# A change to a kernel

A Trainium2 kernel in Tile. Each change is traced through the code before it is run; then its result is given, and at the end why.

## The inputs

From the reference program:

~~~python
D_MODEL = 1024
BATCH = 1
SEQ = 256
DEPTH = 1
SSD_EXPAND = 2
SSD_D_INNER = SSD_EXPAND * D_MODEL
SSD_HEAD_DIM = 64
SSD_HEADS = SSD_D_INNER // SSD_HEAD_DIM
SSD_GROUPS = 4
SSD_HEADS_PER_GROUP = SSD_HEADS // SSD_GROUPS
SSD_STATE = 128
SSD_CONV = 4
SSD_CHUNK = 128
SSD_CONV_CH = SSD_D_INNER + 2 * SSD_GROUPS * SSD_STATE
SSD_DT_MIN = 0.001
SSD_DT_MAX = 0.1
DA_HEAD_DIM = 64
DA_HEADS = D_MODEL // (2 * DA_HEAD_DIM)
DA_V_DIM = 2 * DA_HEAD_DIM
DA_WIDTH = DA_HEADS * 2 * DA_HEAD_DIM
Q_BLOCK = 128
N_BRANCH = 2
D_FF = 2816
EPS = 1e-6
IN_SIZES = [SSD_D_INNER, SSD_CONV_CH, SSD_HEADS, DA_WIDTH, DA_WIDTH, DA_WIDTH, N_BRANCH * D_MODEL]
D_IN_PROJ = sum(IN_SIZES)
IN_SPLITS = np.cumsum(IN_SIZES)[:-1].tolist()
kernel_name = "hybrid_ssd_diffattn_macaron_block"
~~~

The reference program's inputs, by name, type and shape:

~~~text
x: float32 [1, 256, 1024]
ffn1_pre_g: float32 [1, 1024]
ffn1_w_gate: float32 [1, 1024, 2816]
ffn1_w_up: float32 [1, 1024, 2816]
ffn1_w_down: float32 [1, 2816, 1024]
ffn1_post_g: float32 [1, 1024]
mix_pre_g: float32 [1, 1024]
w_in: float32 [1, 1024, 10272]
gate_b: float32 [1, 2048]
ssd_conv_w: float32 [1, 4, 3072]
ssd_conv_b: float32 [1, 3072]
ssd_dt_bias: float32 [1, 32]
ssd_A_log: float32 [1, 32]
ssd_D: float32 [1, 32]
ssd_norm_g: float32 [1, 2048]
ssd_w_branch: float32 [1, 2048, 1024]
da_lambda_q1: float32 [1, 64]
da_lambda_k1: float32 [1, 64]
da_lambda_q2: float32 [1, 64]
da_lambda_k2: float32 [1, 64]
da_subln_g: float32 [1, 128]
da_w_branch: float32 [1, 1024, 1024]
w_out: float32 [1, 1024, 1024]
mix_post_g: float32 [1, 1024]
ffn2_pre_g: float32 [1, 1024]
ffn2_w_gate: float32 [1, 1024, 2816]
ffn2_w_up: float32 [1, 1024, 2816]
ffn2_w_down: float32 [1, 2816, 1024]
ffn2_post_g: float32 [1, 1024]
~~~

## The kernel

This version passes the check below. Parts that the changes do not touch are left out, as marked.

~~~python
from contextlib import ExitStack
import concourse.bass as bass
import concourse.tile as tile
from concourse import mybir
from concourse._compat import with_exitstack
F32 = mybir.dt.float32
F32R = mybir.dt.float32r
AF = mybir.ActivationFunctionType
ALU = mybir.AluOpType
AX = mybir.AxisListType
SILU = "silu_and_others"
EXP_LN = "natural_log_exp_and_others"
SIGMOID = "sigmoid_and_others"
P = 128
T = 256
D = 1024
FF = 2816
KD = D // P
EPS = 1e-6
H_SSD = 32
H_ATT = 8
NEG = -1e30
# ... lines 23 to 25 left out
RAW_BUFS = 3
AHEAD = 3
WARM = 6
FILL = 8
TAIL = 3
BG_US = 2.8
@with_exitstack
def tile_hybrid_layer(ctx: ExitStack, tc: tile.TileContext, x, ffn1_pre_g, ffn1_w_gate, ffn1_w_up,
# ... lines 34 to 38 left out
    const = ctx.enter_context(tc.tile_pool(name="const", bufs=1))
    sb = ctx.enter_context(tc.tile_pool(name="sb", bufs=1))
    ps = ctx.enter_context(tc.tile_pool(name="ps", bufs=1, space=bass.MemoryType.PSUM))
    dram = ctx.enter_context(tc.tile_pool(name="dram", bufs=1, space=bass.MemoryType.DRAM))
    def k4(shape, name, dt=F32):
        return sb.tile(shape, dt, tag="k4", name=name, bufs=K4_BUFS)
    def k3(shape, name, dt=F32):
        return sb.tile(shape, dt, tag="k3", name=name, bufs=K3_BUFS)
    def k2(shape, name, dt=F32):
        return sb.tile(shape, dt, tag="k2", name=name, bufs=K2_BUFS)
    def jk(shape, name):
        return sb.tile(shape, F32, tag="jk", name=name, bufs=2)
    def tiny(n, name):
        return sb.tile([P, n], F32, tag=f"tiny{n}", name=name, bufs=10)
    def pj(name):
        return ps.tile([P, 512], F32, tag="pj", name=name, bufs=3)
    def pjt(name):
        return pj(name).rearrange("p (m t) -> p m t", m=2)
    def bg(shape, name):
        return ps.tile(shape, F32, tag="bg", name=name, bufs=5)
    chunks = []
    def t_chunk(w, k0, c0):
        chunks.append((w[k0:k0 + D, c0:c0 + T].rearrange("(j p) c -> p j c", p=P), [P, KD, T]))
    def s_chunk(w, k0, c0):
        chunks.append((w[k0:k0 + 512, c0:c0 + 512].rearrange("(j p) c -> p j c", p=P), [P, 4, 512]))
    def n_chunk(w, k0):
        chunks.append((w[k0:k0 + 2 * P, :].rearrange("(j p) c -> p j c", p=P), [P, 2, D]))
    w_in2 = w_in[0]
    Z0, XS0, B0, C0, DT0, Q0, KK0, V0, G0 = 0, 2048, 4096, 4608, 5120, 5152, 6176, 7200, 8224
    def ffn_chunks(wg, wu, wd):
        for w in (wg, wu):
            for k0 in (0, 512):
                s_chunk(w[0], k0, 0)
        for j in range(2, FF // T):
            t_chunk(wg[0], 0, j * T)
            t_chunk(wu[0], 0, j * T)
        for j in range(FF // T):
            n_chunk(wd[0], j * T)
    ffn_chunks(ffn1_w_gate, ffn1_w_up, ffn1_w_down)
    for c in range(2):
        for k0 in (0, 512):
# ... lines 80 to 101 left out
    def load_to(n):
        while len(raws) < min(n, len(chunks)):
            i = len(raws)
            src, shape = chunks[i]
            r = sb.tile(shape, F32, tag="raw", name=f"raw{i}", bufs=RAW_BUFS)
            nj = shape[1] // 4 if i == 0 else shape[1] // 2 if i < 4 else shape[1]
            for j in range(0, shape[1], nj):
                nc.sync.dma_start(r[:, j:j + nj, :], src[:, j:j + nj, :])
            raws.append(r)
    def split_steps(ahead=True):
        i = len(splits)
        load_to(i + 1)
# ... lines 114 to 131 left out
    def split_to(n):
        while len(splits) < min(n, len(chunks)):
            for _ in split_steps():
                pass
    def take(ahead=AHEAD):
        i = taken[0]
        taken[0] += 1
        split_to(i + ahead)
        his, los = splits[i]
        splits[i] = None
        nj = chunks[i][1][1] // 2
        return (lambda j: his[j // nj][:, j % nj, :], lambda j: los[j // nj][:, j % nj, :])
    def split(hi, lo, src):
        nc.scalar.copy(hi, src)
        nc.vector.tensor_sub(lo, src, hi.bitcast(F32))
    def mm_t(acc, w, act, k0=0, first=True, last=True):
        (wh, wl), (ah, al, _) = w, act
        acc = acc if isinstance(acc, list) else [acc[:, m, :] for m in range(2)]
        for m in range(2):
            cs = slice(m * P, (m + 1) * P)
            for j in range(KD):
                nc.tensor.matmul(acc[m], wh(j)[:, cs], ah(k0 + j), start=first and j == 0, stop=False)
                nc.tensor.matmul(acc[m], wh(j)[:, cs], al(k0 + j), start=False, stop=False)
            for j in range(KD):
                nc.tensor.matmul(acc[m], wl(j)[:, cs], ah(k0 + j), start=False,
                                 stop=last and j == KD - 1)
    def mm_w(dst, name, w, act):
        (wh, wl), (ah, _, ahl) = w, act
        for m in range(2):
            acc = pj(f"{name}{m}")
            cs = slice(m * P, (m + 1) * P)
            for j in range(KD):
                if j:
                    nc.tensor.matmul(acc[:, :T], wl(j)[:, cs], ah(j), start=False, stop=False)
                nc.tensor.matmul(acc, wh(j)[:, cs], ahl(j), start=j == 0, stop=j == KD - 1)
                if not j:
                    nc.tensor.matmul(acc[:, :T], wl(j)[:, cs], ah(j), start=False, stop=False)
            nc.scalar.copy(dst[:, m, :], acc[:, T:])
            nc.vector.tensor_tensor(dst[:, m, :], acc[:, :T], dst[:, m, :], ALU.add)
    def mm_nat(acc, w, act, k0, first, last, late):
        (wh, wl), (ah, al) = w, act
        pairs = [(ah, wh), (al, wh), (ah, wl)] if late == "w" else [(ah, wh), (ah, wl), (al, wh)]
        terms = [(p, j) for j in range(4) for p in pairs[:2]] if late == "w" else \
            [(p, j) for p in pairs[:2] for j in range(4)]
        terms += [(pairs[2], j) for j in range(4)]
        for i, ((a, b), j) in enumerate(terms):
            nc.tensor.matmul(acc, a(k0 + j), b(j), start=first and i == 0, stop=last and i == 11)
    act_since, act_fence = [], [None]
    order = mybir.DependencyInfo(mybir.DependencyClass.NoSync, mybir.DependencyReason.DATA)
    def act_table(name):
        f = nc.scalar.preload_act_table_set(name)
        for prev in act_since:
            tc.add_manual_dep(f.ins, prev, order, reason="activation table")
        act_since.clear()
        act_fence[0] = f.ins.name
    def act(*args, **kw):
        a = nc.scalar.activation(*args, **kw)
        if act_fence[0] is not None:
            tc.add_manual_dep(a.ins, act_fence[0], order, reason="activation table")
        act_since.append(a.ins.name)
    order_of = [ExitStack()]
    def own_order(*engines):
        order_of[0].enter_context(tc.manual_schedule(engines=set(engines)))
    def free_order():
        order_of[0].close()
    PE, ACT, DVE, SP = (e.engine for e in (nc.tensor, nc.scalar, nc.vector, nc.sync))
    own_order(PE, ACT, DVE, SP)
    stage_a = const.tile([P, P], F32, name="stage_a")
    stage_b = const.tile([P, P], F32, name="stage_b")
    stage_f = const.tile([KD, P], F32, name="stage_f")
    nc.scalar.dma_start(stage_f, ffn1_pre_g[0].rearrange("(c p) -> c p", p=P))
    h = const.tile([P, 2, D], F32, name="h")
# ... lines 204 to 210 left out
    ident = const.tile([P, P], F32, name="ident")
    nc.gpsimd.memset(ident, 1.0)
    nc.gpsimd.affine_select(out=ident, in_=ident, compare_op=ALU.is_equal, fill=0.0, base=0,
                            pattern=[[-1, P]], channel_multiplier=1)
    eps_c = const.tile([P, 1], F32, name="eps_c")
    nc.gpsimd.memset(eps_c, EPS)
    nhalf = const.tile([P, 1], F32, name="nhalf")
    nc.gpsimd.memset(nhalf, -0.5)
    ones = const.tile([P, P], F32, name="ones")
    nc.gpsimd.memset(ones, 1.0)
    pw = bg([P, P], "warm")
    def warm(n):
        for i in range(n):
            nc.tensor.matmul(pw, ident, ident, start=True, stop=True)
    warm(WARM)
    cols_f = const.tile([P, KD], F32, name="cols_f")
    pt = bg([P, KD], "pt_cols_f")
    nc.tensor.transpose(pt, stage_f, ident[:KD, :KD])
    nc.vector.tensor_copy(cols_f, pt)
    cols_a = const.tile([P, P], F32, name="cols_a")
# ... lines 231 to 240 left out
    def new_u(tag):
        for i in range(2):
            uT[i] = sb.tile([P, 4, 2, T], F32R, tag="u8", name=f"u{i}_{tag}", bufs=2)
    act_u = (lambda j: uT[j // 4][:, j % 4, 0, :], lambda j: uT[j // 4][:, j % 4, 1, :],
             lambda j: uT[j // 4][:, j % 4, :, :])
    uh, ul, _ = act_u
    def sum_sq(ss, src, fold, name):
        junk = jk([P, 512], name)
        nc.scalar.activation(junk, src, AF.Square, scale=(fold / D) ** 0.5, accum_out=ss)
    def rstd_of(ss, fold, name):
        r = tiny(1, name)
        nc.gpsimd.tensor_scalar(r, ss[:, 0:1], ss[:, 1:2], fold * EPS, ALU.add, ALU.add)
        f = nc.gpsimd.tensor_tensor(r, r, nhalf, ALU.pow)
        last_pool[0] = f.ins
        return r
    last_pool = [None]
    def turn(b, q, src, g, to, name):
        pu = bg([P, 4, P], f"pu_{name}{b}{q}")
        for i in range(4):
            nc.tensor.transpose(pu[:, i, :], src[:, i * P:(i + 1) * P], ident)
        hi, lo = to(q)
        for i in range(4):
            nc.scalar.activation(hi[:, i, :], pu[:, i, :], AF.Identity, scale=g(q * 4 + i))
        for i in range(4):
            nc.vector.scalar_tensor_tensor(lo[:, i, :], pu[:, i, :], g(q * 4 + i), hi[:, i, :].bitcast(F32),
                                           ALU.mult, ALU.subtract)
        return pu
    def in_u(b):
        bs = slice(b * P, (b + 1) * P)
        return lambda q: (uT[q][:, :, 0, bs], uT[q][:, :, 1, bs])
    def of_block(to):
        parts = [to(q) for q in range(2)]
        return lambda j: parts[j // 4][0][:, j % 4, :], lambda j: parts[j // 4][1][:, j % 4, :]
    def rms(b, tag, eng=None):
        ss = tiny(2, f"ss_{tag}{b}")
        for q in range(2):
            src = h[:, b, halves[q]]
            if eng is nc.vector:
                nc.vector.scalar_tensor_tensor(jk([P, 512], f"sq_{tag}{b}{q}"), src, 1.0 / D, src, ALU.mult,
                                               ALU.mult, accum_out=ss[:, q:q + 1])
            else:
                sum_sq(ss[:, q:q + 1], src, 1.0, f"sq_{tag}{b}{q}")
        return rstd_of(ss, 1.0, f"r_{tag}{b}")
    def unit(b, q, r, tag, eng):
        un = k2([P, 512], f"un_{tag}{b}{q}")
        eng.tensor_scalar(un, h[:, b, halves[q]], r, None, ALU.mult)
        return un
    def diag(r, tag):
        dr = k2([P, P], f"dr_{tag}")
        last_pool[0] = nc.gpsimd.tensor_scalar(dr, ident, r, None, ALU.mult).ins
        return dr
    def rescaled(pus, r, g, tag, dr):
        dr = diag(r, tag) if dr is None else dr
        rb = bg([P, P], f"rb_{tag}")
        nc.tensor.matmul(rb, ones, dr, start=True, stop=True)
# ... lines 296 to 304 left out
        return out
    def set_u(us):
        for q in range(2):
            split(*in_u(0)(q), us[q])
    def post_norm(b, acc, pg, fold, tag):
        ss = tiny(2, f"sp_{tag}{b}")
        og = []
        for q in range(2):
            sum_sq(ss[:, q:q + 1], acc[q], fold, f"jp_{tag}{b}{q}")
            og.append(k2([P, 512], f"og_{tag}{b}{q}"))
            nc.vector.tensor_tensor(og[q], acc[q], pg[:, halves[q]], ALU.mult)
        r = rstd_of(ss, fold, f"rp_{tag}{b}")
        for q in range(2):
            hq = h[:, b, halves[q]]
            nc.vector.scalar_tensor_tensor(hq, og[q], r, hq, ALU.mult, ALU.add)
    def load_gain(v, name):
        pg = k4([P, D], name)
        nc.gpsimd.dma_start(pg, v[0].partition_broadcast(P))
        return pg
    def mm_n(acc, acts, ready, turned):
        n = len(acts) // 2
        held = []
        def one(i, w, parts):
            wh, wl = w
            for kt in range(2):
                ah, al = acts[2 * i + kt]
                for b, qs in parts:
                    ts = slice(b * P, (b + 1) * P)
                    for x_, w_ in ((ah, wh), (al, wh), (ah, wl)):
                        for q in qs:
                            nc.tensor.matmul(acc[b][q], x_[:, ts], w_(kt)[:, halves[q]],
                                             start=i == 0 and kt == 0 and x_ is ah and w_ is wh,
                                             stop=i == n - 1 and kt == 1 and w_ is wl)
# ... lines 338 to 355 left out
    class Norm:
        def __init__(self, tag, g):
            self.tag, self.g, self.pus = tag, g, []
            new_u(tag)
            self.to0 = in_u(0)
            self.dr = None
            self.left = []
        def block0(self):
            for q in range(2):
                self.turn0(q)
            self.r0 = rms(0, self.tag)
        def turn0(self, q):
            self.pus.append(turn(0, q, h[:, 0, halves[q]], self.g, self.to0, self.tag))
        def unit1(self, engs=(nc.vector, nc.vector)):
            r = rms(1, self.tag)
            self.un = [unit(1, q, r, self.tag, engs[q]) for q in range(2)]
        def turn1(self, q):
            turn(1, q, self.un[q], self.g, in_u(1), self.tag)
# ... lines 374 to 388 left out
        def turns1(self):
            for q in range(2):
                self.turn1(q)
        def settle(self):
            for f in self.left:
                f()
            self.left.clear()
        def rescale(self):
            set_u(rescaled(self.pus, self.r0, self.g, self.tag, self.dr))
    def ffn(post_v, tag, norm, ready, turned, then, at, ws=None, **kw):
        gu = []
        gh = k4([P, 4, T], f"gh_{tag}0", F32R)
# ... lines 401 to 403 left out
        def evict(b, i, acc, r):
            if i == 0:
                sgs.append(k2([P, 512], f"sg_{tag}b{b}"))
                act(sgs[b], acc, AF.Silu, scale=1.0 if r is None else r)
            elif r is None:
                nc.vector.tensor_tensor(sgs[b], acc, sgs[b], ALU.mult)
            else:
                nc.vector.scalar_tensor_tensor(sgs[b], acc, r, sgs[b], ALU.mult, ALU.mult)
        def back(b):
            bs = slice(b * P, (b + 1) * P)
            pt_ = bg([P, 4, P], f"pt_{tag}{b}")
            for m in range(4):
                nc.tensor.transpose(pt_[:, m, :], sgs[b][:, m * P:(m + 1) * P], ident)
            split(gh[:, :, bs], gl[:, :, bs], pt_)
        norm.products(ws or [take(1) for _ in range(4)], evict,
                      {n: [f if f else lambda: back(0) for f in fs] for n, fs in at.items()}, **kw)
# ... lines 420 to 436 left out
        acc = [[bg([P, 512], f"acc_{tag}{b}{q}") for q in range(2)] for b in range(2)]
        def done(b):
            post_norm(b, acc[b], pg, 4.0, tag)
            ready(b)
        mm_n(acc, gu, done, turned)
    norm = Norm("f1", lambda j: cols_f[:, j:j + 1])
    raw_u = [k4([P, 4, 2, P], f"raw_u{q}", F32R) for q in range(2)]
    norm.to0 = lambda q: (raw_u[q][:, :, 0, :], raw_u[q][:, :, 1, :])
    norm.r0 = rms(0, "f1")
    r1 = rms(1, "f1", nc.vector)
    norm.un = [unit(1, q, r1, "f1", nc.gpsimd) for q in range(2)]
    norm.dr = diag(norm.r0, "f1")
# ... lines 449 to 454 left out
    def gains():
        after_start.append(last_pool[0])
        with tc.issue_after(after_start[0]):
            for row, n, v in gain_rows:
                nc.gpsimd.dma_start(stage_a[row:row + n, :], v[0].rearrange("(c p) -> c p", p=P))
        pt = bg([P, P], "pt_cols")
        nc.tensor.transpose(pt[:, :n_a], stage_a[:n_a, :], ident[:n_a, :n_a])
        nc.vector.tensor_copy(cols_a[:, :n_a], pt[:, :n_a])
    after_start = []
    def next_norm(tag, name):
        g = lambda j: cols_a[:, col[name] + j:col[name] + j + 1]
        made = []
        def ready(b):
            if b == 0:
                made.append(Norm(tag, g))
            else:
                made[0].unit1()
        return made, ready, lambda: made[0].block0()
# ... lines 473 to 478 left out
    norm = made[0]
# ... lines 480 to 482 left out
    dsk = const.tile([P, 2], F32, name="dsk")
# ... lines 484 to 486 left out
    cols_b = const.tile([P, 112], F32, name="cols_b")
    pt = bg([P, P], "pt_cols_b")
    nc.tensor.transpose(pt[:, :112], stage_b[:112, :], ident[:112, :112])
    nc.vector.tensor_copy(cols_b, pt[:, :112])
    m3 = const.tile([P, 3, P], F32, name="m3")
    nc.gpsimd.memset(m3, 1.0)
    for i in range(2):
        nc.gpsimd.affine_select(out=m3[:, i, :], in_=m3[:, i, :], compare_op=ALU.is_ge, fill=0.0, base=0,
                                pattern=[[1, P]], channel_multiplier=-1)
    tri = m3[:, 0, :]
    after_m = const.tile([P, P], F32, name="after_m")
    nc.gpsimd.memset(after_m, 1.0)
    nc.gpsimd.affine_select(out=after_m, in_=after_m, compare_op=ALU.is_gt, fill=0.0, base=0,
                            pattern=[[-1, P]], channel_multiplier=1)
    dneg = const.tile([P, 3 * P], F32, name="dneg")
    for o, n, off in ((0, P, 0), (P, T, P)):
        v = dneg[:, o:o + n]
        nc.gpsimd.iota(v, pattern=[[1, n]], base=-off, channel_multiplier=-1,
                       allow_small_or_imprecise_dtypes=True)
        nc.gpsimd.affine_select(out=v, in_=v, compare_op=ALU.is_ge, fill=NEG, base=off,
                                pattern=[[-1, n]], channel_multiplier=1)
    dtb = const.tile([P, H_SSD], F32, name="dtb")
    nc.gpsimd.dma_start(dtb, ssd_dt_bias[0].partition_broadcast(P))
    aexp = const.tile([P, H_SSD], F32, name="aexp")
    nc.gpsimd.dma_start(aexp, ssd_A_log[0].partition_broadcast(P))
    lv = const.tile([P, 4, 64], F32, name="lv")
# ... lines 513 to 515 left out
    vt = [k4([P, 2, 512], f"v{b}") for b in range(2)]
    def evict_v(b, c, acc, r):
        if r is None:
            nc.scalar.copy(vt[c][:, b, :], acc)
        else:
            nc.scalar.activation(vt[c][:, b, :], acc, AF.Identity, scale=r)
    norm.products([take(1) for _ in range(4)], evict_v,
                  {3: [norm.turns1], 5: [norm.settle, norm.rescale]})
# ... lines 524 to 528 left out
    g8 = const.tile([P, 1], F32, name="g8")
# ... lines 530 to 541 left out
    dx = const.tile(shp, F32, name="dx")
    nc.vector.tensor_tensor(dx, ptd, dtb.unsqueeze(1).to_broadcast(shp), ALU.add)
    e = const.tile(shp, F32, name="dte")
    w2 = const.tile(shp, F32, name="dtw2")
    pol = const.tile(shp, F32, name="dtp")
    dt = const.tile(shp, F32, name="dt")
    act_table(EXP_LN)
    lp = const.tile([P, 2, 64], F32, name="lp")
    lvv = lv.rearrange("p (a b) d -> p a b d", b=2)
    tc.keep_in_program_order(nc.vector.tensor_tensor(lp, lvv[:, :, 0, :], lvv[:, :, 1, :], ALU.mult))
    ld = const.tile([P, 2], F32, name="ld")
    nc.vector.tensor_reduce(ld, lp, AX.X, ALU.add)
    act(ld, ld, AF.Exp)
    nlam = const.tile([P, 1], F32, name="nlam")
# ... lines 556 to 559 left out
    act(e, e, AF.Exp, scale=-1.0)
# ... lines 561 to 568 left out
    nc.vector.scalar_tensor_tensor(pol, pol, 1.0, e, ALU.add, ALU.mult)
    nc.vector.tensor_scalar(dx, dx, 0.0, None, ALU.max)
    nc.vector.scalar_tensor_tensor(dt, pol, 2.0, dx, ALU.mult, ALU.add)
    av = const.tile(shp, F32, name="av")
    nc.vector.scalar_tensor_tensor(av, dt, -1.0, aexp.unsqueeze(1).to_broadcast(shp), ALU.mult, ALU.mult)
    pac = bg([P, 512], "pac")
    for b in range(2):
        nc.tensor.matmul(pac[:H_SSD, b * P:(b + 1) * P], av[:, b, :], tri, start=True, stop=True)
    nc.tensor.matmul(pac[:, 256:288], tri, av[:, 0, :], start=True, stop=True)
    nc.tensor.matmul(pac[:, 288:320], tri, av[:, 1, :], start=True, stop=True)
    nc.tensor.matmul(pac[:, 320:352], after_m, av[:, 0, :], start=True, stop=True)
    acT = k2([H_SSD, T], "acT")
    nc.scalar.copy(acT, pac[:H_SSD, :T])
    acs = const.tile([P, 3, H_SSD], F32, name="acs")
    nc.scalar.copy(acs, pac[:, 256:352].rearrange("p (a h) -> p a h", a=3))
    acd = dram.tile([H_SSD, T], F32, name="acd")
    nc.gpsimd.dma_start(acd, acT)
    cw = lambda k, c: cols_b[:, k * 24 + c:k * 24 + c + 1]
    def conv(acc, c0, dst):
        for m in range(2):
            c = c0 + m
            nc.scalar.activation(dst[:, m, :], acc[:, m, :], AF.Identity, scale=cw(3, c),
                                 bias=cols_a[:, col["cb"] + c:col["cb"] + c + 1])
            for s in (1, 2, 3):
                nc.vector.scalar_tensor_tensor(dst[:, m, s:], acc[:, m, :T - s], cw(3 - s, c), dst[:, m, s:],
                                               ALU.mult, ALU.add)
        act(dst, dst, AF.Silu)
# ... lines 596 to 598 left out
        acc = pjt(f"pbc{i}")
# ... lines 600 to 603 left out
    cbm = [cbm2[g // 2][:, g % 2, :] for g in range(4)]
    def cb_work():
        for g in range(4):
            pc = bg([P, 3 * P], f"pcb{g}")
            nc.tensor.matmul(pc[:, P:], bT[:, g, :P], cT[:, g, :], start=True, stop=True)
            nc.tensor.matmul(pc[:, :P], bT[:, g, P:], cT[:, g, P:], start=True, stop=True)
            nc.vector.tensor_tensor(cbm[g], pc, m3.rearrange("p a b -> p (a b)"), ALU.mult)
            yield 0.5
    xs = [None] * 4
    sz = [None] * 4
    yh = [None] * 4
    yl = [None] * 4
    def ssd_work(groups):
        for g in groups:
            X = k4([P, 2, 512], f"X{g}")
            for b in range(2):
                px = bg([P, 4, P], f"px{g}{b}")
                for c in range(4):
                    nc.tensor.transpose(px[:, c, :], xs[g][:, c, b * P:(b + 1) * P], ident)
                nc.vector.tensor_tensor(
                    X[:, b, :].rearrange("p (e q) -> p e q", q=64),
                    px.rearrange("p c (e q) -> p (c e) q", q=64),
                    dt[:, b, g * 8:(g + 1) * 8].unsqueeze(2).to_broadcast([P, 8, 64]), ALU.mult)
                yield 0.6
            for hf in range(2):
                acb = k4([P, 4, T], f"acb{g}{hf}")
                r0 = g * 8 + hf * 4
                nc.gpsimd.dma_start(acb, acd[r0:r0 + 4, :].partition_broadcast(P))
                py = bg([P, 2, T], f"py{g}{hf}")
                for pr in range(2):
                    E = k3([P, 2, 3 * P], f"E{g}{hf}{pr}")
                    for i in range(2):
                        hd = r0 + pr * 2 + i
                        lh = pr * 2 + i
                        nc.vector.tensor_scalar(E[:, i, :P], acb[:, lh, P:], acs[:, 1, hd:hd + 1], 0.0,
                                                ALU.subtract, ALU.min)
                        nc.vector.tensor_scalar(E[:, i, P:T], acb[:, lh, :P], acs[:, 0, hd:hd + 1], 0.0,
                                                ALU.subtract, ALU.min)
                        act(E[:, i, T:], acb[:, lh, P:], AF.Exp, bias=acs[:, 2, hd:hd + 1])
                    act(E[:, :, :T], E[:, :, :T], AF.Exp)
                    nc.vector.tensor_tensor(E, E, cbm[g].unsqueeze(1).to_broadcast([P, 2, 3 * P]), ALU.mult)
                    c = hf * 2 + pr
                    for i in range(2):
                        xc = slice(c * P + i * 64, c * P + (i + 1) * 64)
                        os = slice(i * 64, (i + 1) * 64)
                        nc.tensor.matmul(py[os, pr, :], X[:, 0, xc], E[:, i, P:], start=True, stop=False)
                        nc.tensor.matmul(py[os, pr, P:], X[:, 1, xc], E[:, i, :P], start=False, stop=True)
                    dc = 96 + g * 4 + c
                    nc.vector.scalar_tensor_tensor(xs[g][:, c, :], xs[g][:, c, :], cols_b[:, dc:dc + 1],
                                                   py[:, pr, :], ALU.mult, ALU.add)
                    yield 1.8
    def ssd_norm(groups):
        for g in groups:
            nc.vector.tensor_tensor(xs[g], xs[g], sz[g], ALU.mult)
            yield 1.1
            sq = k4([P, 4, T], f"sqy{g}")
            nc.scalar.activation(sq, xs[g], AF.Square)
            nc.vector.tensor_tensor(sq[:, 0:2, :], sq[:, 0:2, :], sq[:, 2:4, :], ALU.add)
            nc.vector.tensor_tensor(sq[:, 0, :], sq[:, 0, :], sq[:, 1, :], ALU.add)
            pn = bg([P, T], f"pn{g}")
            nc.tensor.matmul(pn, ones, sq[:, 0, :], start=True, stop=True)
            rs = sq[:, 1, :]
            act(rs, pn, AF.Ln, scale=1.0 / 512, bias=eps_c)
            act(rs, rs, AF.Exp, scale=-0.5)
            yield 1.0
            for c in range(4):
                n = col["ng"] + g * 4 + c
                nc.vector.scalar_tensor_tensor(xs[g][:, c, :], xs[g][:, c, :], cols_a[:, n:n + 1], rs,
                                               ALU.mult, ALU.mult)
            yh[g] = k4([P, 4, T], f"yh{g}", F32R)
            yl[g] = k4([P, 4, T], f"yl{g}", F32R)
            split(yh[g], yl[g], xs[g])
            xs[g] = sz[g] = None
            yield 2.6
    qT = [None] * 2
    kT = [None] * 2
    oh = [None] * 2
    ol = [None] * 2
    def att_work():
        for hp in range(4):
            po = bg([P, 2, T], f"po{hp}")
            for i in range(2):
                hd = hp * 2 + i
                qh = qT[hd // 4][:, hd % 4, :]
                kh = kT[hd // 4][:, hd % 4, :]
                s = k3([P, 2, 3 * P], f"s{hd}")
                for m in range(2):
                    ms = slice(m * 64, (m + 1) * 64)
                    psc = bg([P, 3 * P], f"psc{hd}{m}")
                    nc.tensor.matmul(psc[:, :P], qh[ms, :P], kh[ms, :P], start=True, stop=True)
                    nc.tensor.matmul(psc[:, P:], qh[ms, P:], kh[ms, :], start=True, stop=True)
                    nc.vector.scalar_tensor_tensor(s[:, m, :], dneg, 2.0 ** -(hd + 1), psc, ALU.mult, ALU.add)
                yield 0.9
                nm = tiny(6, f"nm{hd}")
                nmv = nm.rearrange("p (m b) -> p m b", b=3)
                nc.vector.tensor_reduce(nm, s.rearrange("p m (b k) -> p (m b) k", k=P), AX.X, ALU.max,
                                        negate=True)
                nc.vector.tensor_tensor(nmv[:, :, 1], nmv[:, :, 1], nmv[:, :, 2], ALU.min)
                sm = tiny(4, f"sm{hd}")
                smv = sm.rearrange("p (m b) -> p m b", b=2)
                blk = (slice(0, P), slice(P, 3 * P))
                for m in range(2):
                    for qb in range(2):
                        act(s[:, m, blk[qb]], s[:, m, blk[qb]], AF.Exp, bias=nmv[:, m, qb:qb + 1],
                            accum_out=smv[:, m, qb:qb + 1])
                yield 1.0
                nc.vector.reciprocal(sm, sm)
                nc.vector.tensor_scalar(smv[:, 1, :], smv[:, 1, :], nlam, None, ALU.mult)
                for qb in range(2):
                    s0 = s[:, 0, blk[qb]]
                    nc.vector.tensor_scalar(s0, s0, smv[:, 0, qb:qb + 1], None, ALU.mult)
                    nc.vector.scalar_tensor_tensor(s0, s[:, 1, blk[qb]], smv[:, 1, qb:qb + 1], s0, ALU.mult,
                                                   ALU.add)
                pa = bg([P, 3 * P], f"pa{hd}")
                for i3 in range(3):
                    nc.tensor.transpose(pa[:, i3 * P:(i3 + 1) * P], s[:, 0, i3 * P:(i3 + 1) * P], ident)
                yield 1.3
                aT = k2([P, 3 * P], f"aT{hd}")
                nc.scalar.copy(aT, pa)
                hs = slice((hd % 4) * P, (hd % 4 + 1) * P)
                vh = vt[hd // 4]
                nc.tensor.matmul(po[:, i, :], vh[:, 0, hs], aT[:, :T], start=True, stop=False)
                nc.tensor.matmul(po[:, i, P:], vh[:, 1, hs], aT[:, T:], start=False, stop=True)
            sq = k2([P, 2, T], f"sqo{hp}")
            nc.scalar.activation(sq, po, AF.Square)
            pn = bg([P, 2, T], f"pno{hp}")
            nc.tensor.matmul(pn.rearrange("p a b -> p (a b)"), ones, sq.rearrange("p a b -> p (a b)"),
                             start=True, stop=True)
            act(sq, pn, AF.Ln, scale=1.0 / P, bias=eps_c)
            act(sq, sq, AF.Exp, scale=-0.5)
            nc.vector.scalar_tensor_tensor(sq, po, g8, sq, ALU.mult, ALU.mult)
            if hp % 2 == 0:
                oh[hp // 2] = k4([P, 4, T], f"oh{hp}", F32R)
                ol[hp // 2] = k4([P, 4, T], f"ol{hp}", F32R)
            o = (hp % 2) * 2
            split(oh[hp // 2][:, o:o + 2, :], ol[hp // 2][:, o:o + 2, :], sq)
            yield 1.3
    class Background:
        def __init__(self):
            self.q, self.due = [], 0.0
        def add(self, g):
            self.q.append(g)
        def run(self, us):
            self.due += us
            while self.due > 0 and self.q:
                try:
                    self.due -= next(self.q[0])
                except StopIteration:
                    self.q.pop(0)
            if not self.q:
                self.due = 0.0
        def drain(self):
            self.run(10 ** 6)
    back = Background()
# ... lines 758 to 779 left out
    for c in range(4):
# ... lines 781 to 784 left out
        acc = pjt(f"pq{c}")
# ... lines 786 to 788 left out
        acc = pjt(f"pk{c}")
        mm_t(acc, take(), act_u)
        nc.scalar.copy(kT[c // 2][:, o:o + 2, :], acc)
        back.run(BG_US)
    back.add(att_work())
    def gates(half):
        tiles = []
        for c in range(4):
            if c % 2 == 0:
                tiles.append(k4([P, 4, T], f"gt{half}{c}"))
            acc = pjt(f"pgt{half}{c}")
            mm_t(acc, take(), act_u)
            for m in range(2):
                n = col["gb"] + half * 8 + c * 2 + m
                nc.scalar.activation(tiles[-1][:, (c % 2) * 2 + m, :], acc[:, m, :], AF.Identity,
                                     bias=cols_a[:, n:n + 1])
            back.run(BG_US)
        return tiles
    gt0, gt1 = gates(0), gates(1)
    act_table(SIGMOID)
    for t in gt0 + gt1:
        act(t, t, AF.Sigmoid)
    act_table(EXP_LN)
    while yl[3] is None:
        back.run(0.1)
    act_y = (lambda j: yh[j // 4][:, j % 4, :], lambda j: yl[j // 4][:, j % 4, :], None)
    for c in range(4):
        acc = [pj(f"pws{c}{m}")[:, :T] for m in range(2)]
        mm_t(acc, take(), act_y, 0, True, False)
        back.run(BG_US)
        mm_t(acc, take(), act_y, KD, False, True)
# ... lines 820 to 822 left out
        back.run(BG_US)
    del act_y
    yh = yl = None
    back.drain()
    act_table(SILU)
    act_o = (lambda j: oh[j // 4][:, j % 4, :], lambda j: ol[j // 4][:, j % 4, :], None)
    mg = []
    for c in range(4):
        acc = pjt(f"pwd{c}")
# ... lines 832 to 842 left out
    acc = [[bg([P, 512], f"acc_mx{b}{q}") for q in range(2)] for b in range(2)]
    made, ready, turned = next_norm("f2", "f2")
    def mixed(b):
        post_norm(b, acc[b], pg, 1.0, "mxp")
        ready(b)
    mm_n(acc, mg, mixed, turned)
    ov = out[0].rearrange("(b p) d -> p b d", p=P)
    def store(b):
        for q, eng in enumerate((nc.sync, nc.scalar)):
            eng.dma_start(ov[:, b, halves[q]], h[:, b, halves[q]])
    norm = made[0]
# ... lines 854 to 856 left out
_INS = ['x', 'ffn1_pre_g', 'ffn1_w_gate', 'ffn1_w_up', 'ffn1_w_down', 'ffn1_post_g', 'mix_pre_g', 'w_in',
# ... lines 858 to 861 left out
_OUTS = [((1, 256, 1024), 'float32')]
def kernel(**inputs):
# ... lines 864 to 870 left out
    for name in _INS:
        a = _np.ascontiguousarray(inputs[name])
        arrays[f"in_{name}_dram"] = a
        args.append(nc.dram_tensor(f"in_{name}_dram", a.shape, _mybir.dt.from_np(a.dtype), kind="ExternalInput").ap())
    for i, (shape, dtype) in enumerate(_OUTS):
        dt = _mybir.dt.from_np(_np.dtype(dtype))
        args.append(nc.dram_tensor(f"out_{i}_dram", shape, dt, kind="ExternalOutput").ap())
# ... lines 878 to 883 left out
~~~

## The check

Each version is built for the chip and then run in the instruction-level simulator with its race detector on. The run must end, and the outputs must be finite and agree with the reference within bounds. A version can fail by a data race, a semaphore race, a deadlock, NaN or inf, wrong values, a read of memory that it has not written, or a refusal by the build. The simulator fills memory that was never written with NaN and refuses most reads of bytes that still belong to an earlier tile. Tile gives a tile its slot at its first write; tiles of one tag take their slots in the order in which the code first writes them, while other ready work may be reordered; a deadlock over slots is found when the kernel is built.

## Change 1, to the kernel above

~~~diff
--- before.py
+++ after.py
@@ -144,7 +144,7 @@
     def split(hi, lo, src):
         nc.scalar.copy(hi, src)
         nc.vector.tensor_sub(lo, src, hi.bitcast(F32))
-    def mm_t(acc, w, act, k0=0, first=True, last=True):
+    def mm_t(acc, w, act, k0=0, first=True, last=True, slot=None):
         (wh, wl), (ah, al, _) = w, act
         acc = acc if isinstance(acc, list) else [acc[:, m, :] for m in range(2)]
         for m in range(2):
@@ -155,6 +155,8 @@
             for j in range(KD):
                 nc.tensor.matmul(acc[m], wl(j)[:, cs], ah(k0 + j), start=False,
                                  stop=last and j == KD - 1)
+            if slot and m == 0:
+                slot()
     def mm_w(dst, name, w, act):
         (wh, wl), (ah, _, ahl) = w, act
         for m in range(2):
@@ -189,11 +191,14 @@
         if act_fence[0] is not None:
             tc.add_manual_dep(a.ins, act_fence[0], order, reason="activation table")
         act_since.append(a.ins.name)
-    order_of = [ExitStack()]
+    order_of, ordered = [ExitStack()], [False]
     def own_order(*engines):
-        order_of[0].enter_context(tc.manual_schedule(engines=set(engines)))
+        if not ordered[0]:
+            order_of[0].enter_context(tc.manual_schedule(engines=set(engines)))
+            ordered[0] = True
     def free_order():
         order_of[0].close()
+        ordered[0] = False
     PE, ACT, DVE, SP = (e.engine for e in (nc.tensor, nc.scalar, nc.vector, nc.sync))
     own_order(PE, ACT, DVE, SP)
     stage_a = const.tile([P, P], F32, name="stage_a")
@@ -494,10 +499,6 @@
         nc.gpsimd.affine_select(out=m3[:, i, :], in_=m3[:, i, :], compare_op=ALU.is_ge, fill=0.0, base=0,
                                 pattern=[[1, P]], channel_multiplier=-1)
     tri = m3[:, 0, :]
-    after_m = const.tile([P, P], F32, name="after_m")
-    nc.gpsimd.memset(after_m, 1.0)
-    nc.gpsimd.affine_select(out=after_m, in_=after_m, compare_op=ALU.is_gt, fill=0.0, base=0,
-                            pattern=[[-1, P]], channel_multiplier=1)
     dneg = const.tile([P, 3 * P], F32, name="dneg")
     for o, n, off in ((0, P, 0), (P, T, P)):
         v = dneg[:, o:o + n]
@@ -572,16 +573,17 @@
     av = const.tile(shp, F32, name="av")
     nc.vector.scalar_tensor_tensor(av, dt, -1.0, aexp.unsqueeze(1).to_broadcast(shp), ALU.mult, ALU.mult)
     pac = bg([P, 512], "pac")
-    for b in range(2):
-        nc.tensor.matmul(pac[:H_SSD, b * P:(b + 1) * P], av[:, b, :], tri, start=True, stop=True)
-    nc.tensor.matmul(pac[:, 256:288], tri, av[:, 0, :], start=True, stop=True)
-    nc.tensor.matmul(pac[:, 288:320], tri, av[:, 1, :], start=True, stop=True)
-    nc.tensor.matmul(pac[:, 320:352], after_m, av[:, 0, :], start=True, stop=True)
-    acT = k2([H_SSD, T], "acT")
-    nc.scalar.copy(acT, pac[:H_SSD, :T])
-    acs = const.tile([P, 3, H_SSD], F32, name="acs")
-    nc.scalar.copy(acs, pac[:, 256:352].rearrange("p (a h) -> p a h", a=3))
-    acd = dram.tile([H_SSD, T], F32, name="acd")
+    nc.tensor.matmul(pac[:H_SSD, :P], av[:, 0, :], tri, start=True, stop=True)
+    nc.tensor.matmul(pac[:H_SSD, P:T], av[:, 1, :], tri, start=True, stop=False)
+    nc.tensor.matmul(pac[:H_SSD, P:T], av[:, 0, :], ones, start=False, stop=True)
+    nc.tensor.matmul(pac[:H_SSD, T:3 * P], av[:, 1, :], tri, start=True, stop=True)
+    nc.tensor.matmul(pac[:, 384:416], tri, av[:, 0, :], start=True, stop=True)
+    nc.tensor.matmul(pac[:, 416:448], tri, av[:, 1, :], start=True, stop=True)
+    acT = k2([H_SSD, 3 * P], "acT")
+    nc.scalar.copy(acT, pac[:H_SSD, :3 * P])
+    nacs = const.tile([P, 2, H_SSD], F32, name="nacs")
+    nc.scalar.activation(nacs, pac[:, 384:448].rearrange("p (a h) -> p a h", a=2), AF.Copy, scale=-1.0)
+    acd = dram.tile([H_SSD, 3 * P], F32, name="acd")
     nc.gpsimd.dma_start(acd, acT)
     cw = lambda k, c: cols_b[:, k * 24 + c:k * 24 + c + 1]
     def conv(acc, c0, dst):
@@ -613,7 +615,12 @@
     sz = [None] * 4
     yh = [None] * 4
     yl = [None] * 4
+    decays = {}
+    def load_decays(r0):
+        decays[r0] = k4([P, 2, 3 * P], f"acb{r0}")
+        nc.gpsimd.dma_start(decays[r0], acd[r0:r0 + 2, :].partition_broadcast(P))
     def ssd_work(groups):
+        load_decays(0)
         for g in groups:
             X = k4([P, 2, 512], f"X{g}")
             for b in range(2):
@@ -626,23 +633,19 @@
                     dt[:, b, g * 8:(g + 1) * 8].unsqueeze(2).to_broadcast([P, 8, 64]), ALU.mult)
                 yield 0.6
             for hf in range(2):
-                acb = k4([P, 4, T], f"acb{g}{hf}")
-                r0 = g * 8 + hf * 4
-                nc.gpsimd.dma_start(acb, acd[r0:r0 + 4, :].partition_broadcast(P))
                 py = bg([P, 2, T], f"py{g}{hf}")
                 for pr in range(2):
+                    c = hf * 2 + pr
+                    r0 = g * 8 + c * 2
+                    acb = decays.pop(r0)
+                    if r0 + 2 < H_SSD:
+                        load_decays(r0 + 2)
                     E = k3([P, 2, 3 * P], f"E{g}{hf}{pr}")
                     for i in range(2):
-                        hd = r0 + pr * 2 + i
-                        lh = pr * 2 + i
-                        nc.vector.tensor_scalar(E[:, i, :P], acb[:, lh, P:], acs[:, 1, hd:hd + 1], 0.0,
-                                                ALU.subtract, ALU.min)
-                        nc.vector.tensor_scalar(E[:, i, P:T], acb[:, lh, :P], acs[:, 0, hd:hd + 1], 0.0,
-                                                ALU.subtract, ALU.min)
-                        act(E[:, i, T:], acb[:, lh, P:], AF.Exp, bias=acs[:, 2, hd:hd + 1])
-                    act(E[:, :, :T], E[:, :, :T], AF.Exp)
-                    nc.vector.tensor_tensor(E, E, cbm[g].unsqueeze(1).to_broadcast([P, 2, 3 * P]), ALU.mult)
-                    c = hf * 2 + pr
+                        act(E[:, i, P:], acb[:, i, :T], AF.Exp, bias=nacs[:, 0, r0 + i:r0 + i + 1])
+                        act(E[:, i, :P], acb[:, i, T:], AF.Exp, bias=nacs[:, 1, r0 + i:r0 + i + 1])
+                    nc.vector.scalar_tensor_tensor(E, E, 1.0, cbm[g].unsqueeze(1).to_broadcast([P, 2, 3 * P]),
+                                                   ALU.min, ALU.mult)
                     for i in range(2):
                         xc = slice(c * P + i * 64, c * P + (i + 1) * 64)
                         os = slice(i * 64, (i + 1) * 64)
@@ -651,21 +654,22 @@
                     dc = 96 + g * 4 + c
                     nc.vector.scalar_tensor_tensor(xs[g][:, c, :], xs[g][:, c, :], cols_b[:, dc:dc + 1],
                                                    py[:, pr, :], ALU.mult, ALU.add)
-                    yield 1.8
+                    yield 1.4
     def ssd_norm(groups):
-        for g in groups:
+        def one(g):
             nc.vector.tensor_tensor(xs[g], xs[g], sz[g], ALU.mult)
-            yield 1.1
             sq = k4([P, 4, T], f"sqy{g}")
             nc.scalar.activation(sq, xs[g], AF.Square)
+            yield 1.2
             nc.vector.tensor_tensor(sq[:, 0:2, :], sq[:, 0:2, :], sq[:, 2:4, :], ALU.add)
             nc.vector.tensor_tensor(sq[:, 0, :], sq[:, 0, :], sq[:, 1, :], ALU.add)
+            yield 1.1
             pn = bg([P, T], f"pn{g}")
             nc.tensor.matmul(pn, ones, sq[:, 0, :], start=True, stop=True)
             rs = sq[:, 1, :]
             act(rs, pn, AF.Ln, scale=1.0 / 512, bias=eps_c)
             act(rs, rs, AF.Exp, scale=-0.5)
-            yield 1.0
+            yield 0.1
             for c in range(4):
                 n = col["ng"] + g * 4 + c
                 nc.vector.scalar_tensor_tensor(xs[g][:, c, :], xs[g][:, c, :], cols_a[:, n:n + 1], rs,
@@ -674,70 +678,122 @@
             yl[g] = k4([P, 4, T], f"yl{g}", F32R)
             split(yh[g], yl[g], xs[g])
             xs[g] = sz[g] = None
-            yield 2.6
+            yield 2.8
+        todo = [one(g) for g in groups]
+        under_way = []
+        while todo or under_way:
+            if todo and len(under_way) < 2:
+                under_way.append(todo.pop(0))
+            for w in list(under_way):
+                us = next(w, None)
+                if us is None:
+                    under_way.remove(w)
+                else:
+                    yield us
     qT = [None] * 2
     kT = [None] * 2
     oh = [None] * 2
     ol = [None] * 2
-    def att_work():
-        for hp in range(4):
-            po = bg([P, 2, T], f"po{hp}")
-            for i in range(2):
-                hd = hp * 2 + i
-                qh = qT[hd // 4][:, hd % 4, :]
-                kh = kT[hd // 4][:, hd % 4, :]
-                s = k3([P, 2, 3 * P], f"s{hd}")
-                for m in range(2):
-                    ms = slice(m * 64, (m + 1) * 64)
-                    psc = bg([P, 3 * P], f"psc{hd}{m}")
-                    nc.tensor.matmul(psc[:, :P], qh[ms, :P], kh[ms, :P], start=True, stop=True)
-                    nc.tensor.matmul(psc[:, P:], qh[ms, P:], kh[ms, :], start=True, stop=True)
-                    nc.vector.scalar_tensor_tensor(s[:, m, :], dneg, 2.0 ** -(hd + 1), psc, ALU.mult, ALU.add)
-                yield 0.9
-                nm = tiny(6, f"nm{hd}")
-                nmv = nm.rearrange("p (m b) -> p m b", b=3)
-                nc.vector.tensor_reduce(nm, s.rearrange("p m (b k) -> p (m b) k", k=P), AX.X, ALU.max,
-                                        negate=True)
-                nc.vector.tensor_tensor(nmv[:, :, 1], nmv[:, :, 1], nmv[:, :, 2], ALU.min)
-                sm = tiny(4, f"sm{hd}")
-                smv = sm.rearrange("p (m b) -> p m b", b=2)
-                blk = (slice(0, P), slice(P, 3 * P))
-                for m in range(2):
-                    for qb in range(2):
-                        act(s[:, m, blk[qb]], s[:, m, blk[qb]], AF.Exp, bias=nmv[:, m, qb:qb + 1],
-                            accum_out=smv[:, m, qb:qb + 1])
-                yield 1.0
-                nc.vector.reciprocal(sm, sm)
-                nc.vector.tensor_scalar(smv[:, 1, :], smv[:, 1, :], nlam, None, ALU.mult)
+    blk = (slice(0, P), slice(P, 3 * P))
+    class Head:
+        def __init__(self, hd, pair):
+            self.hd, self.pair = hd, pair
+        def scores(self):
+            hd = self.hd
+            qh = qT[hd // 4][:, hd % 4, :]
+            kh = kT[hd // 4][:, hd % 4, :]
+            self.s = s = k3([P, 2, 3 * P], f"s{hd}")
+            for m in range(2):
+                ms = slice(m * 64, (m + 1) * 64)
+                psc = bg([P, 3 * P], f"psc{hd}{m}")
+                nc.tensor.matmul(psc[:, :P], qh[ms, :P], kh[ms, :P], start=True, stop=True)
+                nc.tensor.matmul(psc[:, P:], qh[ms, P:], kh[ms, :], start=True, stop=True)
+                nc.vector.scalar_tensor_tensor(s[:, m, :], dneg, 2.0 ** -(hd + 1), psc, ALU.mult, ALU.add)
+            nm = tiny(6, f"nm{hd}")
+            nmv = nm.rearrange("p (m b) -> p m b", b=3)
+            nc.vector.tensor_reduce(nm, s.rearrange("p m (b k) -> p (m b) k", k=P), AX.X, ALU.max, negate=True)
+            nc.vector.tensor_tensor(nmv[:, :, 1], nmv[:, :, 1], nmv[:, :, 2], ALU.min)
+            sm = tiny(4, f"sm{hd}")
+            self.smv = smv = sm.rearrange("p (m b) -> p m b", b=2)
+            for m in range(2):
                 for qb in range(2):
-                    s0 = s[:, 0, blk[qb]]
-                    nc.vector.tensor_scalar(s0, s0, smv[:, 0, qb:qb + 1], None, ALU.mult)
-                    nc.vector.scalar_tensor_tensor(s0, s[:, 1, blk[qb]], smv[:, 1, qb:qb + 1], s0, ALU.mult,
-                                                   ALU.add)
-                pa = bg([P, 3 * P], f"pa{hd}")
-                for i3 in range(3):
-                    nc.tensor.transpose(pa[:, i3 * P:(i3 + 1) * P], s[:, 0, i3 * P:(i3 + 1) * P], ident)
-                yield 1.3
-                aT = k2([P, 3 * P], f"aT{hd}")
-                nc.scalar.copy(aT, pa)
-                hs = slice((hd % 4) * P, (hd % 4 + 1) * P)
-                vh = vt[hd // 4]
-                nc.tensor.matmul(po[:, i, :], vh[:, 0, hs], aT[:, :T], start=True, stop=False)
-                nc.tensor.matmul(po[:, i, P:], vh[:, 1, hs], aT[:, T:], start=False, stop=True)
-            sq = k2([P, 2, T], f"sqo{hp}")
-            nc.scalar.activation(sq, po, AF.Square)
-            pn = bg([P, 2, T], f"pno{hp}")
-            nc.tensor.matmul(pn.rearrange("p a b -> p (a b)"), ones, sq.rearrange("p a b -> p (a b)"),
-                             start=True, stop=True)
-            act(sq, pn, AF.Ln, scale=1.0 / P, bias=eps_c)
-            act(sq, sq, AF.Exp, scale=-0.5)
-            nc.vector.scalar_tensor_tensor(sq, po, g8, sq, ALU.mult, ALU.mult)
+                    act(s[:, m, blk[qb]], s[:, m, blk[qb]], AF.Exp, bias=nmv[:, m, qb:qb + 1],
+                        accum_out=smv[:, m, qb:qb + 1])
+        def combine(self):
+            s, smv = self.s, self.smv
+            c = tiny(2, f"c{self.hd}")
+            nc.vector.reciprocal(c, smv[:, 1, :])
+            nc.vector.scalar_tensor_tensor(c, c, nlam, smv[:, 0, :], ALU.mult, ALU.mult)
+            nc.vector.scalar_tensor_tensor(self.pair.eps[:, self.hd % 2, :], smv[:, 0, :], EPS, smv[:, 0, :],
+                                           ALU.mult, ALU.mult)
+            for qb in range(2):
+                s0 = s[:, 0, blk[qb]]
+                nc.vector.scalar_tensor_tensor(s0, s[:, 1, blk[qb]], c[:, qb:qb + 1], s0, ALU.mult, ALU.add)
+        def turn(self):
+            pa = bg([P, 3 * P], f"pa{self.hd}")
+            for i3 in range(3):
+                nc.tensor.transpose(pa[:, i3 * P:(i3 + 1) * P], self.s[:, 0, i3 * P:(i3 + 1) * P], ident)
+            self.aT = k2([P, 3 * P], f"aT{self.hd}")
+            nc.scalar.copy(self.aT, pa)
+            self.s = None
+        def values(self):
+            i, aT = self.hd % 2, self.aT
+            if i == 0:
+                self.pair.po = bg([P, 2, 2, P], f"po{self.hd // 2}")
+            po = self.pair.po
+            hs = slice((self.hd % 4) * P, (self.hd % 4 + 1) * P)
+            vh = vt[self.hd // 4]
+            nc.tensor.matmul(po[:, i, 0, :], aT[:, :P], vh[:, 0, hs], start=True, stop=True)
+            nc.tensor.matmul(po[:, i, 1, :], aT[:, P:T], vh[:, 0, hs], start=True, stop=False)
+            nc.tensor.matmul(po[:, i, 1, :], aT[:, T:], vh[:, 1, hs], start=False, stop=True)
+    class Pair:
+        def __init__(self, hp):
+            self.hp = hp
+            self.eps = tiny(4, f"eps{hp}").rearrange("p (i b) -> p i b", b=2)
+        def norm(self):
+            po = self.po.rearrange("p i b e -> p (i b) e")
+            self.o = k2([P, 4, P], f"o{self.hp}")
+            nc.scalar.activation(self.o, po, AF.Square)
+            r = tiny(4, f"ro{self.hp}")
+            nc.vector.tensor_reduce(r, self.o, AX.X, ALU.add)
+            nc.vector.scalar_tensor_tensor(r, r, 1.0 / P, self.eps.rearrange("p i b -> p (i b)"), ALU.mult,
+                                           ALU.add)
+            act(r, r, AF.Ln)
+            act(r, r, AF.Exp, scale=-0.5)
+            nc.vector.tensor_tensor(self.o, po, r.unsqueeze(2).to_broadcast([P, 4, P]), ALU.mult)
+        def turn(self):
+            hp = self.hp
+            pt = bg([P, 4, P], f"pto{hp}")
+            for i in range(4):
+                nc.tensor.transpose(pt[:, i, :], self.o[:, i, :], ident)
             if hp % 2 == 0:
                 oh[hp // 2] = k4([P, 4, T], f"oh{hp}", F32R)
                 ol[hp // 2] = k4([P, 4, T], f"ol{hp}", F32R)
             o = (hp % 2) * 2
-            split(oh[hp // 2][:, o:o + 2, :], ol[hp // 2][:, o:o + 2, :], sq)
+            hi, lo = (w[hp // 2][:, o:o + 2, :].rearrange("p i t -> p (i t)") for w in (oh, ol))
+            pt = pt.rearrange("p i t -> p (i t)")
+            nc.scalar.activation(hi, pt, AF.Identity, scale=g8)
+            nc.vector.scalar_tensor_tensor(lo, pt, g8, hi.bitcast(F32), ALU.mult, ALU.subtract)
+    def att_work():
+        pairs = [Pair(hp) for hp in range(4)]
+        heads = [Head(hd, pairs[hd // 2]) for hd in range(H_ATT)]
+        for n in range(H_ATT + 2):
+            if n < H_ATT:
+                heads[n].scores()
+                yield 2.3
+            if 0 < n <= H_ATT:
+                heads[n - 1].turn()
+            if n < H_ATT:
+                heads[n].combine()
             yield 1.3
+            if 0 < n <= H_ATT:
+                heads[n - 1].values()
+                if n % 2 == 0:
+                    pairs[n // 2 - 1].norm()
+                    yield 1.8
+            if n >= 3 and n % 2 == 1:
+                pairs[(n - 3) // 2].turn()
+                yield 0.8
     class Background:
         def __init__(self):
             self.q, self.due = [], 0.0
@@ -791,18 +847,21 @@
         nc.scalar.copy(kT[c // 2][:, o:o + 2, :], acc)
         back.run(BG_US)
     back.add(att_work())
+    own_order(PE)
+    def slot():
+        back.run(BG_US / 2)
     def gates(half):
         tiles = []
         for c in range(4):
             if c % 2 == 0:
                 tiles.append(k4([P, 4, T], f"gt{half}{c}"))
             acc = pjt(f"pgt{half}{c}")
-            mm_t(acc, take(), act_u)
+            mm_t(acc, take(), act_u, slot=slot)
             for m in range(2):
                 n = col["gb"] + half * 8 + c * 2 + m
                 nc.scalar.activation(tiles[-1][:, (c % 2) * 2 + m, :], acc[:, m, :], AF.Identity,
                                      bias=cols_a[:, n:n + 1])
-            back.run(BG_US)
+            slot()
         return tiles
     gt0, gt1 = gates(0), gates(1)
     act_table(SIGMOID)
@@ -814,13 +873,13 @@
     act_y = (lambda j: yh[j // 4][:, j % 4, :], lambda j: yl[j // 4][:, j % 4, :], None)
     for c in range(4):
         acc = [pj(f"pws{c}{m}")[:, :T] for m in range(2)]
-        mm_t(acc, take(), act_y, 0, True, False)
-        back.run(BG_US)
-        mm_t(acc, take(), act_y, KD, False, True)
+        mm_t(acc, take(), act_y, 0, True, False, slot)
+        slot()
+        mm_t(acc, take(), act_y, KD, False, True, slot)
         for m in range(2):
             t = gt0[c // 2][:, (c % 2) * 2 + m, :]
             nc.vector.tensor_tensor(t, acc[m], t, ALU.mult)
-        back.run(BG_US)
+        slot()
     del act_y
     yh = yl = None
     back.drain()
~~~

### Trace

1. The diff in order.
 - `mm_t` gains `slot`, called after the m == 0 group.
 - `own_order`/`free_order` gain a flag.
 - `after_m` is removed.
 - `pac` (tag bg, one bank) gets new columns 0:384 and 384:448. `acT` becomes [32, 384], `nacs` [P, 2, 32] replaces `acs`, and `acd` becomes [32, 384].
 - `load_decays` writes k4 tiles [P, 2, 384], one head pair ahead.
 - In `ssd_work`, exp comes straight from `acb` and the clamp moves after it.
 - `ssd_norm` runs two groups at once.
 - Attention becomes `Head`/`Pair`, with tags k4, k3, k2, tiny2, tiny4, tiny6 and bg.
 - `own_order(PE)` is called before the gates, and from there on `slot()` replaces the whole `back.run(BG_US)` calls.

2. Can `slot` break an open accumulation? With `pjt`, `acc[0]` and `acc[1]` share a 2 KiB bank. The m == 0 chain ends with `stop=True` at j = 7, then `slot()` runs background matmuls into bg banks, and then m == 1 starts. In the `pws` loop the chain stays open over two `mm_t` calls, but each m has its own `pj` tile and therefore its own bank. A background `start` clears bits only in its own bank, as the Trainium skill's PSUM page states for `first_mm`. Closed.

3. The `pac` order: start on [:32, 0:128]; start on [:32, 128:256]; add into 128:256 with `start=False`; start on 256:384; start on 384:416; start on 416:448. The only adding matmul directly follows its own start, so its bits are set. Later starts clear bits but leave data. The end is column 448, under 512. `scalar.copy` and `activation` read after these writes through tracked dependencies. Closed.

4. The values. Let c0 and c1 be the in-block cumulative sums and S0 the total of block 0. `av[:, 0, :]` against `ones` adds S0 to each column, so a row of `acT` is c0 | S0+c1 | c1. `nacs` is -c0 | -c1. Then `E[:, i, P:]` = exp(acb[:T] - c0[s]). Its first 128 columns are the diagonal of block 0; the next 128 are S0 + c1[t] - c0[s]. The old bias was the `after_m` suffix S0 - c0[s], which is the same number. `E[:, i, :P]` = exp(c1[t] - c1[s]). The `cbm` columns are :P for block 1, then the two parts from block 0, masked by `m3` 0, 1 and 2. They match.

5. Does moving the clamp change the result? For t ≥ s the exponent is ≤ 0 and the factor ≤ 1, so `ALU.min` with 1.0 does nothing beyond rounding. For t < s the exponent is positive and the value may be huge; min gives 1.0, and the mask's 0 in `cbm` gives 0. Even inf becomes 1.0 before the multiply, so inf*0 is never formed. But can exp give inf in SBUF? It needs an in-block decay over about 88.7 across up to 127 steps, an average of 0.70 per step. `ssd_A_log` and the `dt` values are not printed; `SSD_DT_MAX` is 0.1, so on bias alone exp(A_log) would have to pass 7. This stays possible, and it matters only if an intermediate inf counts as a failure; the output stays finite.

6. The `load_decays` loop. Start: `load_decays(0)`. g = 0, c = 0: r0 = 0, pop 0, load 2. c = 1: pop 2, load 4. Middle, g = 2, c = 0: r0 = 16, loaded at r0 = 14. Last, g = 3, c = 3: r0 = 30, pop 30, and 32 < 32 is false. Each `acd[r0:r0 + 2, :]` read stays within 32 rows. `acd` is written by the DMA before the generator runs, and Tile orders the read. 768 floats fit under the 1024 of the other k4 tiles. X, the current and the next `acb` need three slots where X and one `acb` needed two.

7. `ssd_norm` with two groups: `sqy0` and `sqy1` can be live together, one more than before. All later releases depend only on earlier-coded instructions: `xs[0]`, `sz[0]` and `sqy0` end at `split` or earlier, before `yh1` is first written. `K4_BUFS` is in a left-out line, so the total cannot be formed. The background finishes `ssd_work` before it takes the next generator if the queue order is as usual, so the two peaks do not add. The exit test holds: `yl[3]` is set at the last group's fourth stage, after groups 0 to 2.

8. The `Head` schedule. n = 0: scores 0, combine 0. n = 1: scores 1, turn 0, combine 1, values 0. n = 2: scores 2, turn 1, combine 2, values 1, `pairs[0].norm()`. n = 3: scores 3, turn 2, combine 3, values 2, `pairs[0].turn()`. n = 8: turn 7, values 7, norm of pair 3. n = 9: turn of pair 3. Every `turn` follows its own `combine` one trip earlier. Two `s` tiles are live in k3 where one was needed. bg needs `po`, one or two `psc` or a `pa`, and `pto`: at n = 3 `po0` ended with `norm`, and `po1` starts in values 2. That is within five banks.

9. The tiny tags have 10 slots. `eps0`..`eps3` are named early but take a slot at first write, in `combine`. Live in tiny4 are at most two `eps`, two `sm` and one `ro`. `eps[:, 1, :]` is written by combine 1 at n = 1 and read by norm at n = 2. Both halves are written. Closed.

10. The algebra: before, s0/m0 + nlam*s1/m1. Now it is s0 + (nlam*m0/m1)*s1, which is m0 times that. The mean square is then m0² times larger, and `eps` = m0*EPS*m0 scales the epsilon equally, so `r` cancels m0. The order (i b) of `po`, `r` and `eps` is the same.

11. `values`: aT[:, :P] is q0 by keys 0, P:T is q1 by keys 0, T: is q1 by keys 1. Used as the stationary operand with v moving, the output is [query, e] of 128 by 128. The start of [i, 1] follows the complete [i, 0], and the add follows its own start. The transposed `pt` has (i b q), which flattens to (i t) of `oh`. `g8` is per partition e, correct after the turn. `hi` is read back by bitcast as `split` does. The vector operation has one PSUM tensor, `pt`; likewise `norm` has only `po`. Operands are legal.

12. `own_order(PE)` with the flag: a later call is a no-op until `free_order`. PE runs in code order, which is likely a valid order. Table fences are NoSync edges to earlier instructions and make no cycle. `Square`, `Identity` and `Copy` are fillers in every set according to the ScalarE page's account of cheap functions; `Copy` is not named otherwise.

13. Weighing. No data fault is found. The riskiest new access is the unclamped `act(E[:, i, :P], ...)`, whose overflow is closed for the output by `ALU.min, ALU.mult` against `cbm`; an inf on the way is the main residual (E), then slot pressure in k4 and k3 (D). The forecast is a pass.

Verdict before the run: it passes the check (chance of passing: 66 in 100).

### Result

The version produced NaN or inf.

~~~text
NonfiniteError: dt.float32@acb8_3125_set+384:[[768, 128], [1, 256]]_acted has 971 nonfinite elements, 2.9632568359375%
~~~

## Trying a fix

Step 5 found it: the message's `acb8` at +384, 256 wide, is `acb[:, 1, :T]`, head 9, through the unclamped `act(E[:, i, P:], ...)`. Its 971 nonfinite elements are 2.963 per cent of 128 x 256. `act(E[:, i, :P], ...)` has the same slip.

~~~diff
--- before.py
+++ after.py
@@ -643,6 +643,9 @@
                     E = k3([P, 2, 3 * P], f"E{g}{hf}{pr}")
                     for i in range(2):
-                        act(E[:, i, P:], acb[:, i, :T], AF.Exp, bias=nacs[:, 0, r0 + i:r0 + i + 1])
-                        act(E[:, i, :P], acb[:, i, T:], AF.Exp, bias=nacs[:, 1, r0 + i:r0 + i + 1])
+                        nc.vector.tensor_scalar(E[:, i, P:], acb[:, i, :T], nacs[:, 0, r0 + i:r0 + i + 1], 0.0,
+                                                ALU.add, ALU.min)
+                        nc.vector.tensor_scalar(E[:, i, :P], acb[:, i, T:], nacs[:, 1, r0 + i:r0 + i + 1], 0.0,
+                                                ALU.add, ALU.min)
+                    act(E, E, AF.Exp)
                     nc.vector.scalar_tensor_tensor(E, E, 1.0, cbm[g].unsqueeze(1).to_broadcast([P, 2, 3 * P]),
                                                    ALU.min, ALU.mult)
~~~

Both column ranges of `E` now hold exponents of at most 0 before the single `act(E, E, AF.Exp)`, so no exponential overflows. Causal entries keep their values, and `cbm` still zeroes the rest. No tile is added; `E` is first written by the vector engine, as before the change. The later `ALU.min` is harmless. What remains is a second fault in the rewritten attention or in the slot order that the early stop hid, a moderate risk. Chance of passing: 85 in 100.

The patched version passed the check.

The run confirms that no exponential overflows once both ranges of `E` are clamped, and that no second fault shows under this check; it was not run on a chip. The patch cures the fault. It gives up the exponentials taken straight from `acb`, at four vector operations per head pair. It also clamps `E[:, i, T:]`, whose exponent is never positive, and leaves `ALU.min` with 1.0 redundant; neither was tested alone.

## Why change 1 failed

The deciding rule is the check's own, shown by the message: the result of an activation must be finite, whatever a later instruction does with it. Before the change `ALU.subtract, ALU.min` with 0.0 stood before `AF.Exp` on both diagonal blocks, so no masked entry could reach exp with a positive argument. The one exp left without a clamp, on `E[:, i, T:]`, had an argument that is never positive.

On a chip, an inf would become 1.0 and then 0, so likely only the checker objects.

The trace in hindsight. Step 5 found the mechanism, then left it as mattering "only if an intermediate inf counts as a failure", and step 13 forecast a pass. The forecast therefore rested on a small decay that no printed line gives. The figure in step 5, exp(A_log) above 7 with `SSD_DT_MAX` at 0.1, is no bound: nothing printed limits `ssd_A_log` or `dt` to below it, and `dx` adds a projection to the bias. The removed clamp to 0.0 before exp was the only printed bound.

Step 13 also named `E[:, i, :P]`, while the message reports the `P:` access; both have the flaw.

Step 12 went further than the ScalarE page: the fillers given there for every set are relu, copy, identity and abs, so that sentence does not close `Square`.

The slot doubts of steps 6, 7 and 8 did not come true. The patched version keeps the `load_decays` prefetch, the two-group `ssd_norm` and the two live `s` tiles, and it builds and passes.

To carry over. When a clamp moves from before an exp to after it, bound the argument over the masked elements too, and count an intermediate inf as a failure under this check even where a later min and mask remove it.
